# A change to a kernel

A Trainium2 kernel in Tile. Each change is traced through the code before it is run; then its result is given, and at the end why.

## The inputs

From the reference program:

~~~python
D_MODEL = 2048
BATCH = 1
SEQ = 256
DEPTH = 1
N_DIFF_HEADS = 8
DIFF_QK_DIM = 64
DIFF_V_DIM = 2 * DIFF_QK_DIM
N_DSA_HEADS = 8
DSA_HEAD_DIM = 128
N_IDX_HEADS = 16
IDX_DIM = 64
INDEX_TOPK = 256
D_FF = ((8 * D_MODEL // 3 + 255) // 256) * 256
ROPE_THETA = 500000.0
ROPE_FRACTION = 4
Q_BLOCK = 128
ADA_CHUNKS = 6
RMS_EPS = 1e-6
DIFF_Q = N_DIFF_HEADS * 2 * DIFF_QK_DIM
DIFF_K = N_DIFF_HEADS * 2 * DIFF_QK_DIM
DIFF_V = N_DIFF_HEADS * DIFF_V_DIM
DSA_Q = N_DSA_HEADS * DSA_HEAD_DIM
DSA_K = DSA_HEAD_DIM
DSA_V = DSA_HEAD_DIM
IDX_Q = N_IDX_HEADS * IDX_DIM
IDX_K = IDX_DIM
IDX_W = N_IDX_HEADS
PROJ_SIZES = (DIFF_Q, DIFF_K, DIFF_V, DSA_Q, DSA_K, DSA_V, IDX_Q, IDX_K, IDX_W)
PROJ_TOTAL = sum(PROJ_SIZES)
MIX_WIDTH = DIFF_V + N_DSA_HEADS * DSA_HEAD_DIM
kernel_name = "hybrid_diffattn_dsa_swiglu_adaln"
_drawn_inputs = setup_inputs
def setup_inputs(seed: int = 0) -> dict:
    key = jax.random.key(seed)
    ks = jax.random.split(key, 20)
    f32 = jnp.float32
    def nrm(k, shape, scale):
        return jax.random.normal(k, shape, f32) * scale
    def gain(k, shape):
        return 1.0 + 0.05 * jax.random.normal(k, shape, f32)
    x = jax.random.normal(ks[0], (BATCH, SEQ, D_MODEL), f32)
    c = jax.random.normal(ks[1], (BATCH, D_MODEL), f32)
    offset = jax.random.randint(ks[2], (BATCH, 1), 0, 1024, dtype=jnp.int32)
    positions = (jnp.arange(SEQ, dtype=jnp.int32)[None, :] + offset).astype(jnp.int32)
    return {
        "x": x,
        "c": c,
        "positions": positions,
        "w_ada": nrm(ks[3], (DEPTH, D_MODEL, ADA_CHUNKS * D_MODEL), 0.5 * D_MODEL ** -0.5),
        "b_ada": nrm(ks[4], (DEPTH, ADA_CHUNKS * D_MODEL), 0.02),
        "g_attn_pre": gain(ks[5], (DEPTH, D_MODEL)),
        "g_attn_post": gain(ks[6], (DEPTH, D_MODEL)),
        "g_ffn_pre": gain(ks[7], (DEPTH, D_MODEL)),
        "g_ffn_post": gain(ks[8], (DEPTH, D_MODEL)),
        "w_in": nrm(ks[9], (DEPTH, D_MODEL, PROJ_TOTAL), D_MODEL ** -0.5),
        "lambda_q1": nrm(ks[10], (DEPTH, DIFF_QK_DIM), 0.1),
        "lambda_k1": nrm(ks[11], (DEPTH, DIFF_QK_DIM), 0.1),
        "lambda_q2": nrm(ks[12], (DEPTH, DIFF_QK_DIM), 0.1),
        "lambda_k2": nrm(ks[13], (DEPTH, DIFF_QK_DIM), 0.1),
        "g_diff_sub": gain(ks[14], (DEPTH, DIFF_V_DIM)),
        "w_o": nrm(ks[15], (DEPTH, MIX_WIDTH, D_MODEL), MIX_WIDTH ** -0.5),
        "w_gate": nrm(ks[16], (DEPTH, D_MODEL, D_FF), D_MODEL ** -0.5),
        "w_up": nrm(ks[17], (DEPTH, D_MODEL, D_FF), D_MODEL ** -0.5),
        "w_down": nrm(ks[18], (DEPTH, D_FF, D_MODEL), D_FF ** -0.5),
    }
def setup_inputs(seed=0):
    import zlib
    import numpy as np
    out = dict(_drawn_inputs(seed))
    spreads = {}
    factors = {'g_attn_post': 3.584,
     'g_ffn_pre': 2.887,
     'g_ffn_post': 3.92,
     'lambda_q1': 8.0,
     'lambda_q2': 2.864,
     'g_diff_sub': 4.143}
    for name, (base, spread) in spreads.items():
        noise = np.random.default_rng([zlib.crc32(name.encode()), seed]).standard_normal(out[name].shape)
        drawn = base * np.exp(spread * noise) if base else spread * noise
        out[name] = __import__('jax').numpy.asarray(drawn.astype(out[name].dtype))
    for name, factor in factors.items():
        out[name] = (out[name] * factor).astype(out[name].dtype)
    return out
~~~

## The kernel

This version passes the check below.

~~~python
import math
from contextlib import ExitStack
import numpy as np
import concourse.bacc as _bacc
import concourse.bass as bass
import concourse.tile as tile
from concourse import mybir
from concourse.bass_utils import run_bass_kernel_spmd as _run
from concourse.masks import make_identity
from concourse._compat import with_exitstack
F32 = mybir.dt.float32
F32R = mybir.dt.float32r
I32 = mybir.dt.int32
BF16 = mybir.dt.bfloat16
AF = mybir.ActivationFunctionType
ALU = mybir.AluOpType
AX = mybir.AxisListType
PSUM = bass.MemoryType.PSUM
P = 128
S = 256
T = 2
D = 2048
KT = D // P
NPROJ = 5456
DFF = 5632
EPS = 1e-6
NEG = -(2.0 ** 100)
TOPK = min(256, S // 4)
C_DQ, C_DK, C_DV, C_SQ, C_SK, C_SV, C_IQ, C_IK, C_IW = (
    0, 1024, 2048, 3072, 4096, 4224, 4352, 5376, 5440)
LAM_INIT = 0.8 - 0.6 * math.exp(-0.3 * 0)
IDX_SCALE = (16 ** -0.5) * (64 ** -0.5)
INV_FREQ = [float(np.float32(500000.0 ** (-(2 * i) / 32.0))) for i in range(16)]
TWO_PI = 2.0 * math.pi
GROUPS = (1, 1, 2, 4, 8)
GA_DVE = (2, 3)
F_DVE = (2,)
A_DVE = ()
X_AT = (512, 1024, 2048)
PIN = True
RATE = (1, 1, 1, 2)
ATT = 1
FRATE = 2
RAW = 6
WB = 3
AHEAD = 3
GF_EVERY = 2
NSPLIT = 2
NCOLS = 113
CW1 = 6.28125
CW2 = 0.0019350051879882812
CW3 = TWO_PI - CW1 - CW2
class Packed:
    def __init__(self, flat):
        self.flat, self.at, self.loads = flat, 0, []
    def take(self, k0, nk, c0, n):
        a, self.at = self.at, self.at + P * nk * n
        self.loads.append((a, k0, nk, c0, n))
        return self.flat[a:self.at].rearrange("(p k n) -> p k n", k=nk, n=n)
    def lay_out(self, w):
        o = np.empty(w.size, w.dtype)
        assert self.at == w.size
        for a, k0, nk, c0, n in self.loads:
            v = w[k0 * P:(k0 + nk) * P, c0:c0 + n].reshape(nk, P, n)
            o[a:a + P * nk * n] = v.transpose(1, 0, 2).reshape(-1)
        return o
@with_exitstack
def layer(ctx, tc, x, vecs, positions, w_ada, b_ada, g_attn_post, g_ffn_post, w_in, lambda_q1,
          lambda_k1, lambda_q2, lambda_k2, w_o, w_gate, w_up, w_down, out):
    nc = tc.nc
    PE, DVE, ACT, POOL, SP = nc.tensor, nc.vector, nc.scalar, nc.gpsimd, nc.sync
    uid = [0]
    def nm(s):
        uid[0] += 1
        return f"{s}{uid[0]}"
    const = ctx.enter_context(tc.tile_pool(name="const", bufs=1))
    wp = ctx.enter_context(tc.tile_pool(name="wp", bufs=1))
    big = ctx.enter_context(tc.tile_pool(name="big", bufs=1))
    mmp = ctx.enter_context(tc.tile_pool(name="mmp", bufs=4, space=PSUM))
    trp = ctx.enter_context(tc.tile_pool(name="trp", bufs=3, space=PSUM))
    adp = ctx.enter_context(tc.tile_pool(name="adp", bufs=1, space=PSUM))
    def mm_bank():
        return mmp.tile([P, 512], F32, tag="mm", name=nm("mm"))
    def tr_bank():
        return trp.tile([P, 512], F32, tag="tr", name=nm("tr"))
    def ct(shape, name, dt=F32):
        return const.tile(shape, dt, tag=name, name=name)
    ident = ct([P, P], "ident")
    make_identity(nc, ident)
    ones = ct([P, P], "ones")
    POOL.memset(ones, 1.0)
    nhalf = ct([P, 8], "nhalf")
    POOL.memset(nhalf, -0.5)
    M = ct([P, 384], "mask")
    POOL.memset(M, 0.0)
    for c0 in (0, 256):
        POOL.affine_select(out=M[:, c0:c0 + P], in_=M[:, c0:c0 + P], pattern=[[-1, P]],
                           compare_op=ALU.is_ge, fill=NEG, base=0, channel_multiplier=1)
    warm = ct([P, 1], "warm")
    ACT.activation(warm, nhalf[:, 0:1], AF.Silu)
    sel = ct([P, 2], "sel")
    for i in range(2):
        DVE.tensor_reduce(sel[:, i:i + 1], ident[:, i::32], axis=AX.X, op=ALU.add)
    cols = ct([P, NCOLS], "cols")
    SP.dma_start(cols, vecs)
    pos_i = ct([P, T], "pos_i", I32)
    ACT.dma_start(pos_i, positions[0].rearrange("(t p) -> p t", p=P))
    class Halves:
        def __init__(self, name, nk):
            self.parts = [big.tile([P, nk, S], F32R, tag=f"big{i}", name=nm(name)) for i in range(2)]
        def __getitem__(self, at):
            return self.parts[at[1]][(at[0],) + at[2:]]
    xs = big.tile([P, T, D], F32, tag="big0", name="xs")
    xT = big.tile([P, KT, S], F32, tag="big1", name="xT")
    xd = x[0].rearrange("(t p) d -> p t d", p=P)
    for t in range(T):
        SP.dma_start(xs[:, t], xd[:, t])
    gA, bA, gF, bF = cols[:, 16:32], cols[:, 32:64], cols[:, 64:80], cols[:, 80:112]
    csil = ct([P, KT], "csil")
    ACT.activation(csil, cols[:, 0:16], AF.Silu)
    c33 = ct([P, KT, 33], "c33")
    POOL.memset(c33, 0.0)
    DVE.tensor_copy(c33[:, :, 1], csil)
    def rstd(o, ss, n, width, eng=DVE):
        t_ = const.tile([P, n], F32, tag=f"rs{n}", name=nm("rs"), bufs=2)
        eng.tensor_scalar(t_, ss, 1.0 / width, EPS, op0=ALU.mult, op1=ALU.add)
        POOL.tensor_tensor(o, t_, nhalf[:, :n], op=ALU.pow)
    def wload(rows, k0, nk, c0, n, more=None, pin=False):
        raw = wp.tile([P, 2048], F32, tag="raw", name=nm("raw"), bufs=RAW)
        rv = raw[:, :nk * n].rearrange("p (k n) -> p k n", n=n)
        SP.dma_start(rv, rows.take(k0, nk, c0, n))
        parts = {}
        for a in range(0, nk, 2):
            m = min(2, nk - a)
            step = min(n, 1024 // m)
            for b in range(0, n, step):
                w = min(step, n - b)
                if more is not None and a + m == nk:
                    hi = more.tile([P, 1024], F32R, tag="xhi", name=nm("xhi"))
                    lo = more.tile([P, 1024], F32R, tag="xlo", name=nm("xlo"))
                else:
                    hi = wp.tile([P, 1024], F32R, tag="whi", name=nm("whi"), bufs=WB)
                    lo = wp.tile([P, 1024], F32R, tag="wlo", name=nm("wlo"), bufs=WB)
                hv = hi[:, :m * w].rearrange("p (k n) -> p k n", n=w)
                lv = lo[:, :m * w].rearrange("p (k n) -> p k n", n=w)
                src = rv[:, a:a + m, b:b + w]
                made = [ACT.activation(hv, src, AF.Copy),
                        DVE.tensor_tensor(lv, src, hv.bitcast(F32), op=ALU.subtract)]
                if pin:
                    for i in made:
                        tc.keep_in_program_order(i)
                for i in range(m):
                    for q in range(0, w, 512):
                        e = min(q + 512, w)
                        parts[k0 + a + i, (b + q) // 512] = (hv[:, i, q:e], lv[:, i, q:e])
        return parts
    def mm3(ps, L, lk, t, whi, wlo, start, stop, pin=False):
        hi, lo = L[:, 0, lk, t * P:(t + 1) * P], L[:, 1, lk, t * P:(t + 1) * P]
        i = PE.matmul(ps, lhsT=hi, rhs=whi, start=start, stop=False)
        if pin:
            tc.keep_in_program_order(i)
        PE.matmul(ps, lhsT=hi, rhs=wlo, start=False, stop=False)
        PE.matmul(ps, lhsT=lo, rhs=whi, start=False, stop=stop)
    modA = ct([P, 2, KT], "modA")
    modF = ct([P, 2, KT], "modF")
    units, loaded, used, after = [], [0], [0], []
    def ada_block(col0s, n, on_pe, finish, brow=None):
        st = {}
        kk = 2048 // n
        nu = KT // kk
        nb = len(col0s)
        def new_acc(b):
            st["acc", b] = wp.tile([P, 512], F32, tag="aacc", name=nm("aacc"), bufs=2)
        def load(b, u):
            if u == 0 and brow is not None and (b == 0 or not on_pe):
                new_acc(b)
                if not on_pe:
                    POOL.memset(st["acc", b], 0.0)
                SP.dma_start(st["acc", b][0:1], brow)
            raw = wp.tile([P, 2048], F32, tag="raw", name=nm("raw"), bufs=RAW)
            st[b, u] = raw.rearrange("p (k n) -> p k n", n=n)
            SP.dma_start(st[b, u], w_ada.take(u * kk, kk, col0s[b], n))
        def use(b, u):
            if u == 0 and b == 0 and on_pe:
                st["ps"] = adp.tile([P, 512], F32, tag="ad", name=nm("ad"))
            if u == 0 and brow is None and not on_pe:
                new_acc(b)
            for i in range(kk):
                k = u * kk + i
                w = st[b, u][:, i, :]
                if on_pe:
                    j = k % 4
                    extra = brow is not None and j == 0
                    PE.matmul(st["ps"][32 * j:32 * j + 32, :n], lhsT=c33[:, k, 1 - b:33 - b], rhs=w,
                              start=(b == 0 and k < 4), stop=(b == nb - 1 and k >= 12 and not extra),
                              tile_position=(0, 32 * j))
                    continue
                acc = st["acc", b][:, :n]
                if k == 0 and brow is None:
                    DVE.tensor_scalar(acc, w, csil[:, 0:1], None, op0=ALU.mult)
                else:
                    DVE.scalar_tensor_tensor(acc, w, csil[:, k:k + 1], acc, op0=ALU.mult, op1=ALU.add)
            if u == nu - 1 and b == nb - 1:
                if on_pe:
                    if brow is None:
                        new_acc(0)
                    acc = st["acc", 0]
                    if brow is not None:
                        PE.matmul(st["ps"][0:32, :n], lhsT=ident[0:1, 0:32], rhs=acc[0:1, :n],
                                  start=False, stop=True, tile_position=(0, 0))
                    ACT.activation(acc[:, :n], st["ps"][:, :n], AF.Copy)
                    after.append(lambda: finish([acc]))
                else:
                    after.append(lambda: finish([st["acc", b] for b in range(nb)]))
        for b in range(nb):
            for u in range(nu):
                units.append((lambda b=b, u=u: load(b, u), lambda b=b, u=u: use(b, u)))
    def ada_loads():
        while loaded[0] < min(len(units), used[0] + AHEAD):
            units[loaded[0]][0]()
            loaded[0] += 1
    def ada_finish():
        while after:
            after.pop(0)()
    def ada_step(n=1):
        for _ in range(n):
            ada_finish()
            ada_loads()
            if used[0] < len(units):
                units[used[0]][1]()
                used[0] += 1
        ada_loads()
    def ada_until(n):
        if used[0] < n:
            ada_step(n - used[0])
        ada_finish()
    def ada_cols(dst, chunk, bcol, g, col, n, on_pe):
        m, k0 = n // P, col // P
        def finish(accs):
            ps = tr_bank()
            for i in range(m):
                if len(accs) == 1:
                    PE.matmul(ps[:, 2 * i:2 * i + 2], lhsT=accs[0][:, i * P:(i + 1) * P], rhs=sel,
                              start=True, stop=True)
                else:
                    for b in range(2):
                        PE.matmul(ps[:, 2 * i + b:2 * i + b + 1], lhsT=accs[b][:, i * P:(i + 1) * P],
                                  rhs=ones[:, 0:1], start=True, stop=True)
            d = dst[:, :, k0:k0 + m]
            DVE.tensor_tensor(d, ps[:, :2 * m].rearrange("p (m b) -> p b m", b=2),
                              bcol.rearrange("p (b k) -> p b k", b=2)[:, :, k0:k0 + m], op=ALU.add)
            DVE.scalar_tensor_tensor(d[:, 1], d[:, 1], 1.0, g[:, k0:k0 + m], op0=ALU.add, op1=ALU.mult)
        ada_block([chunk * D + col, (chunk + 1) * D + col], n, on_pe, finish)
    def ada_gate(G, chunk, col, on_pe):
        c0 = chunk * D + col
        def finish(accs):
            ps = tr_bank()
            PE.matmul(ps, lhsT=ones, rhs=accs[0], start=True, stop=True)
            DVE.tensor_tensor(G[:, col:col + 512], ps, G[:, col:col + 512], op=ALU.mult)
        ada_block([c0], 512, on_pe, finish, b_ada[0:1, c0:c0 + 512])
    ssx = ct([P, T], "ssx")
    rx = ct([P, T], "rx")
    for t in range(T):
        ACT.activation(xT[:, 8 * t:8 * t + 8], xs[:, t].rearrange("p (k q) -> p k q", q=S), AF.Square, accum_out=ssx[:, t:t + 1])
    rstd(rx, ssx, T, D)
    msx = ct([P, T], "msx")
    DVE.tensor_scalar(msx, ssx, 1.0 / D, EPS, op0=ALU.mult, op1=ALU.add)
    st3 = ct([P, T, 3, 5], "st3")
    POOL.memset(st3, 0.0)
    POOL.memset(st3[:, :, 0, 4:5], EPS)
    def x_tiles(k0):
        for t in range(T):
            xc = xs[:, t, k0 * P:(k0 + 4) * P]
            DVE.tensor_scalar(xc, xc, rx[:, t:t + 1], None, op0=ALU.mult)
            tr = tr_bank()
            for i in range(4):
                PE.transpose(tr[:, i * P:(i + 1) * P], xs[:, t, (k0 + i) * P:(k0 + i + 1) * P], ident)
            ACT.activation(xT[:, k0:k0 + 4, t * P:(t + 1) * P],
                           tr.rearrange("p (k q) -> p k q", k=4), AF.Copy)
    x_tiles(0)
    def make_h(H, src, mod, k, qs=slice(0, S), lk=None, on_act=True):
        lk = k if lk is None else lk
        n = qs.stop - qs.start
        hf = wp.tile([P, S], F32, tag="hf", name=nm("hf"), bufs=2)
        hi, lo = H[:, 0, lk, qs], H[:, 1, lk, qs]
        if on_act:
            ACT.activation(hf[:, :n], src, AF.Identity, bias=mod[:, 0, k:k + 1], scale=mod[:, 1, k:k + 1])
            ACT.activation(hi, hf[:, :n], AF.Copy)
        else:
            ACT.activation(hi, src, AF.Identity, bias=mod[:, 0, k:k + 1], scale=mod[:, 1, k:k + 1])
            DVE.tensor_scalar(hf[:, :n], src, mod[:, 1, k:k + 1], mod[:, 0, k:k + 1],
                              op0=ALU.mult, op1=ALU.add)
        DVE.tensor_tensor(lo, hf[:, :n], hi.bitcast(F32), op=ALU.subtract)
    ph1 = ExitStack()
    pp = ph1.enter_context(tc.tile_pool(name="pp", bufs=1))
    PR = pp.tile([P, T, NPROJ], F32, tag="PR", name="PR")
    Hs = {}
    def group_h(gi, k0, nk):
        if gi % 2:
            H = big.tile([P, 2, max(GROUPS[1::2]), S], F32R, tag="big0", name=nm("h"))
        else:
            H = pp.tile([P, 2, max(GROUPS[0::2]), S], F32R, tag="h0", name=nm("h"))
        for k in range(nk):
            make_h(H, xT[:, k0 + k, :], modA, k0 + k, lk=k)
        Hs[gi] = H
    lam_t = ct([P, 2], "lam_t")
    nlam = ct([P, 1], "nlam")
    def rope(t, c0, heads, d):
        rot = d // 4
        f = rot // 2
        n = heads * rot
        xv = PR[:, t, c0:c0 + heads * d].rearrange("p (h d) -> p h d", d=d)[:, :, :rot] \
            .rearrange("p h (s f) -> p h s f", s=2)
        cst, snt = (cs8, sn8) if f == 8 else (cs, sn)
        m1 = pp.tile([P, P], F32, tag="rp1", name=nm("rp1"), bufs=1)
        m2 = pp.tile([P, P], F32, tag="rp2", name=nm("rp2"), bufs=1)
        v1 = m1[:, :n].rearrange("p (h s f) -> p h s f", s=2, f=f)
        v2 = m2[:, :n].rearrange("p (h s f) -> p h s f", s=2, f=f)
        DVE.tensor_tensor(v1, xv, cst[:, t, None, None, :].to_broadcast([P, heads, 2, f]), op=ALU.mult)
        for s in range(2):
            DVE.tensor_tensor(v2[:, :, s, :], xv[:, :, 1 - s, :],
                               snt[:, t, s, None, :].to_broadcast([P, heads, f]), op=ALU.mult)
        DVE.tensor_tensor(xv, v1, v2, op=ALU.add)
    score = pp.tile([P, 384], F32, tag="score", name="score")
    nsel = pp.tile([P, 384], F32, tag="nsel", name="nsel")
    iwS = pp.tile([P, T, 16], F32, tag="iwS", name="iwS")
    ikT = pp.tile([P, S], F32, tag="ikT", name="ikT")
    skT = pp.tile([P, S], F32, tag="skT", name="skT")
    SEG = (slice(0, 128), slice(128, 384))
    acc_started = [False]
    def idx_keys():
        ik2 = pp.tile([P, T, 2, 64], F32, tag="on", name="ik2", bufs=2)
        tr = tr_bank()
        for t in range(T):
            src = PR[:, t, C_IK:C_IK + 64]
            DVE.tensor_copy(ik2[:, t], src[:, None, :].to_broadcast([P, 2, 64]))
            DVE.tensor_scalar(iwS[:, t], PR[:, t, C_IW:C_IW + 16], IDX_SCALE, None, op0=ALU.mult)
            PE.transpose(tr[:, t * P:(t + 1) * P], ik2[:, t].rearrange("p a b -> p (a b)"), ident)
        DVE.tensor_copy(ikT, tr[:, :S])
    def to_T(dst_cols):
        tr = tr_bank()
        for i, (t, c0) in enumerate(dst_cols):
            PE.transpose(tr[:, i * P:(i + 1) * P], PR[:, t, c0:c0 + P], ident)
        n = len(dst_cols) * P
        o = pp.tile([P, 512], F32, tag="qT", name=nm("qT"), bufs=2)
        ACT.activation(o[:, :n], tr[:, :n], AF.Copy)
        return o
    def idx_pairs(p0):
        st = {}
        def s0():
            st["q"] = to_T([(0, C_IQ + p0 * P), (1, C_IQ + p0 * P),
                            (0, C_IQ + (p0 + 1) * P), (1, C_IQ + (p0 + 1) * P)])
        def pair(j):
            sc = [tr_bank() for _ in range(2)]
            for t in range(T):
                for i in range(2):
                    r = slice(64 * i, 64 * i + 64)
                    PE.matmul(sc[i][:, SEG[t]], lhsT=st["q"][r, (2 * j + t) * P:(2 * j + t + 1) * P],
                              rhs=ikT[r, :P * (t + 1)], start=True, stop=True)
            for i in range(2):
                rl = pp.tile([P, 384], F32, tag="pT", name=nm("rl"), bufs=2)
                ACT.activation(rl, sc[i][:, :384], AF.Relu)
                h = 2 * (p0 + j) + i
                for t in range(T):
                    w = iwS[:, t, h:h + 1]
                    if not acc_started[0]:
                        DVE.tensor_scalar(score[:, SEG[t]], rl[:, SEG[t]], w, None, op0=ALU.mult)
                    else:
                        DVE.scalar_tensor_tensor(score[:, SEG[t]], rl[:, SEG[t]], w,
                                                 score[:, SEG[t]], op0=ALU.mult, op1=ALU.add)
                acc_started[0] = True
        return [s0, lambda: pair(0), lambda: pair(1)]
    jobs, newjobs, active = [], [], []
    def attn_step(admit=1):
        for _ in range(admit):
            if jobs:
                active.append(jobs.pop(0))
        for j in list(active):
            j.pop(0)()
            if not j:
                active.remove(j)
    def top_k():
        m8 = pp.tile([P, T, 8], F32, tag="m8", name="m8")
        def head():
            tr = tr_bank()
            for t in range(T):
                PE.transpose(tr[:, t * P:(t + 1) * P], PR[:, t, C_SK:C_SK + P], ident)
            DVE.tensor_copy(skT, tr[:, :S])
            DVE.tensor_tensor(score, score, M, op=ALU.add)
        def rounds(r0):
            for r in range(r0, r0 + 2):
                for t in range(T):
                    src = (score if r == 0 else nsel)[:, SEG[t]]
                    DVE.max(m8[:, t], src)
                    DVE.match_replace(nsel[:, SEG[t]], m8[:, t], src, NEG)
        def tail():
            DVE.tensor_tensor(nsel, nsel, score, op=ALU.is_equal)
            DVE.tensor_scalar(nsel, nsel, NEG, None, op0=ALU.mult)
        return [head] + [lambda r=r: rounds(r) for r in range(0, TOPK // 8, 2)] + [tail]
    mixT = [None]
    mixed = set()
    def scores(mms):
        sc = [tr_bank() for _ in range(2)]
        for t in range(T):
            for i in range(2):
                l, r = mms(i, t)
                PE.matmul(sc[i][:, SEG[t]], lhsT=l, rhs=r, start=True, stop=True)
        return sc
    def softmax_parts(sc, mask, scale):
        s = pp.tile([P, 2, 384], F32, tag="sc", name=nm("s"), bufs=2)
        mn = pp.tile([P, 2, T], F32, tag="mx", name=nm("mx"), bufs=2)
        l = pp.tile([P, 2, T], F32, tag="l", name=nm("l"), bufs=2)
        for i in range(2):
            for t in range(T):
                DVE.tensor_tensor_reduce(out=s[:, i, SEG[t]], in0=sc[i][:, SEG[t]], in1=mask[:, SEG[t]],
                                         scale=-scale, scalar=2.0 ** 120, op0=ALU.add, op1=ALU.min,
                                         accum_out=mn[:, i, t:t + 1])
            for t in range(T):
                ACT.activation(s[:, i, SEG[t]], s[:, i, SEG[t]], AF.Exp, scale=-1.0,
                               bias=mn[:, i, t:t + 1], accum_out=l[:, i, t:t + 1])
        return s, l
    def p_T(s2d):
        tr = tr_bank()
        for i in range(3):
            PE.transpose(tr[:, i * P:(i + 1) * P], s2d[:, i * P:(i + 1) * P], ident)
        o = pp.tile([P, 384], F32, tag="pT", name=nm("pT"), bufs=2)
        ACT.activation(o, tr[:, :384], AF.Copy)
        return o
    def dsa_pair(j):
        mt = mixT[0]
        c0 = C_SQ + 2 * j * P
        st = {}
        def s0():
            st["q"] = to_T([(0, c0), (1, c0), (0, c0 + P), (1, c0 + P)])
        def s1():
            qT = st["q"]
            sc = scores(lambda i, t: (qT[:, (2 * i + t) * P:(2 * i + t + 1) * P], skT[:, :P * (t + 1)]))
            st["s"], st["l"] = softmax_parts(sc, nsel, 128 ** -0.5)
        def s2():
            s, l = st["s"], st["l"]
            DVE.reciprocal(l, l)
            for i in range(2):
                for t in range(T):
                    ACT.activation(s[:, i, SEG[t]], s[:, i, SEG[t]], AF.Copy, scale=l[:, i, t:t + 1])
            st["p"] = [p_T(s[:, i]) for i in range(2)]
        def s3():
            o = tr_bank()
            v0, v1 = PR[:, 0, C_SV:C_SV + P], PR[:, 1, C_SV:C_SV + P]
            for i in range(2):
                pT, b = st["p"][i], 256 * i
                PE.matmul(o[:, b:b + P], lhsT=v0, rhs=pT[:, 0:128], start=True, stop=True)
                PE.matmul(o[:, b + P:b + 256], lhsT=v0, rhs=pT[:, 128:256], start=True, stop=False)
                PE.matmul(o[:, b + P:b + 256], lhsT=v1, rhs=pT[:, 256:384], start=False, stop=True)
            k = 8 + 2 * j
            ov = o.rearrange("p (k q) -> p k q", k=2)
            ACT.activation(mt[:, 0, k:k + 2, :], ov, AF.Copy)
            DVE.tensor_tensor(mt[:, 1, k:k + 2, :], ov, mt[:, 0, k:k + 2, :].bitcast(F32),
                              op=ALU.subtract)
            mixed.update((k, k + 1))
        return [s0, s1, s2, s3]
    def diff_head(h):
        mt = mixT[0]
        cq, ck, cv = C_DQ + h * P, C_DK + h * P, C_DV + h * P
        st = {}
        def s0():
            st["qk"] = to_T([(0, cq), (1, cq), (0, ck), (1, ck)])
        def s1():
            qk = st["qk"]
            sc = scores(lambda i, t: (qk[64 * i:64 * i + 64, t * P:(t + 1) * P],
                                      qk[64 * i:64 * i + 64, 256:256 + P * (t + 1)]))
            st["s"], st["l"] = softmax_parts(sc, M, 64 ** -0.5)
        def s2():
            s, l = st["s"], st["l"]
            rl = st["rl"] = pp.tile([P, 2, T], F32, tag="rcp", name=nm("rcp"), bufs=4)
            DVE.reciprocal(rl, l)
            w = pp.tile([P, T], F32, tag="w", name=nm("w"), bufs=2)
            DVE.scalar_tensor_tensor(w, l[:, 0, :], nlam, rl[:, 1, :], op0=ALU.mult, op1=ALU.mult)
            for t in range(T):
                DVE.scalar_tensor_tensor(s[:, 0, SEG[t]], s[:, 1, SEG[t]], w[:, t:t + 1],
                                         s[:, 0, SEG[t]], op0=ALU.mult, op1=ALU.add)
            st["a"] = p_T(s[:, 0])
        def s3():
            aT, rl = st["a"], st["rl"]
            v0, v1 = PR[:, 0, cv:cv + P], PR[:, 1, cv:cv + P]
            o = tr_bank()
            PE.matmul(o[:, 0:P], lhsT=aT[:, 0:128], rhs=v0, start=True, stop=True)
            PE.matmul(o[:, P:256], lhsT=aT[:, 128:256], rhs=v0, start=True, stop=False)
            PE.matmul(o[:, P:256], lhsT=aT[:, 256:384], rhs=v1, start=False, stop=True)
            on = st["on"] = pp.tile([P, T, P], F32, tag="on", name=nm("on"), bufs=2)
            ss = pp.tile([P, T], F32, tag="ss", name=nm("ss"), bufs=2)
            for t in range(T):
                ACT.activation(on[:, t], o[:, t * P:(t + 1) * P], AF.Square, scale=rl[:, 0, t:t + 1],
                               accum_out=ss[:, t:t + 1])
            rs = pp.tile([P, T], F32, tag="rsd", name=nm("rsd"), bufs=2)
            rstd(rs, ss, T, P)
            POOL.tensor_tensor(rs, rs, rl[:, 0, :], op=ALU.mult)
            for t in range(T):
                ACT.activation(on[:, t], o[:, t * P:(t + 1) * P], AF.Copy, scale=rs[:, t:t + 1])
        def s4():
            tr = tr_bank()
            for t in range(T):
                PE.transpose(tr[:, t * P:(t + 1) * P], st["on"][:, t], ident)
            ACT.activation(mt[:, 0, h, :], tr[:, :S], AF.Copy, scale=g08)
            DVE.scalar_tensor_tensor(mt[:, 1, h, :], tr[:, :S], g08, mt[:, 0, h, :].bitcast(F32),
                                     op0=ALU.mult, op1=ALU.subtract)
            mixed.add(h)
        return [s0, s1, s2, s3, s4]
    Ga = big.tile([P, D], F32, tag="Ga", name="Ga")
    def attend(ci):
        c0 = ci * 512
        for t in range(T):
            if ci == 10:
                rope(t, C_IQ + 12 * 64, 5, 64)
            elif ci == 9:
                rope(t, C_IQ + 4 * 64, 8, 64)
            elif ci == 8:
                rope(t, C_IQ, 4, 64)
                rope(t, C_SK, 1, 128)
            elif ci in (6, 7):
                rope(t, c0, 4, 128)
            elif ci < 4:
                rope(t, c0, 8, 64)
        if ci == 10:
            idx_keys()
            newjobs.append(idx_pairs(6))
        elif ci == 9:
            newjobs.extend([idx_pairs(2), idx_pairs(4)])
        elif ci == 8:
            newjobs.extend([idx_pairs(0), top_k()])
        elif ci in (6, 7):
            newjobs.extend([dsa_pair(2 * (ci - 6) + j) for j in range(2)])
        elif ci in (2, 3):
            newjobs.extend([diff_head(4 * (ci - 2) + j) for j in range(4)])
    g08 = ct([P, 1], "g08")
    DVE.tensor_scalar(g08, cols[:, 112:113], 1.0 - LAM_INIT, None, op0=ALU.mult)
    invf = ct([P, 16], "invf")
    for i in range(16):
        POOL.memset(invf[:, i:i + 1], INV_FREQ[i])
    posf = ct([P, T], "posf")
    DVE.tensor_copy(posf, pos_i)
    ang = ct([P, T, 16], "ang")
    for t in range(T):
        DVE.tensor_scalar(ang[:, t], invf, posf[:, t:t + 1], None, op0=ALU.mult)
    turn_i = ct([P, T, 16], "turn_i", I32)
    turn = ct([P, T, 16], "turn")
    DVE.tensor_scalar(turn, ang, 1.0 / TWO_PI, None, op0=ALU.mult)
    DVE.tensor_copy(turn_i, turn)
    DVE.tensor_copy(turn, turn_i)
    for cw in (CW1, CW2, CW3):
        DVE.scalar_tensor_tensor(ang, turn, -cw, ang, op0=ALU.mult, op1=ALU.add)
    for sgn in (1.0, -1.0):
        DVE.tensor_scalar(turn, ang, sgn * math.pi, sgn * -TWO_PI,
                          op0=ALU.is_gt if sgn > 0 else ALU.is_lt, op1=ALU.mult)
        DVE.tensor_tensor(ang, ang, turn, op=ALU.add)
    DVE.tensor_scalar(ang, ang, 3.1415925, -3.1415925, op0=ALU.min, op1=ALU.max)
    sn = ct([P, T, 2, 16], "sn")
    cs = ct([P, T, 16], "cs")
    ACT.activation(sn[:, :, 1, :], ang, AF.Sin)
    ACT.activation(cs, ang, AF.Sin, scale=0.5)
    DVE.tensor_scalar(sn[:, :, 0, :], sn[:, :, 1, :], -1.0, None, op0=ALU.mult)
    DVE.tensor_tensor(cs, cs, cs, op=ALU.mult)
    DVE.tensor_scalar(cs, cs, -2.0, 1.0, op0=ALU.mult, op1=ALU.add)
    sn8 = ct([P, T, 2, 8], "sn8")
    cs8 = ct([P, T, 8], "cs8")
    DVE.tensor_copy(sn8.rearrange("p t s f -> p (t s) f"),
                    sn.rearrange("p t s f -> p (t s) f")[:, :, ::2])
    DVE.tensor_copy(cs8, cs[:, :, ::2])
    sizes = GROUPS
    need, k0 = [], 0
    for gi, nk in enumerate(sizes):
        k = k0
        while k < k0 + nk:
            w = next(w for w in (4, 2, 1) if w <= k0 + nk - k)
            ada_cols(modA, 0, bA, gA, k * P, w * P, k not in A_DVE)
            k += w
        need.append(len(units))
        k0 += nk
    order = (0, 2, 4, 10, 9, 8, 1, 3, 5, 6, 7)
    while used[0] < need[0]:
        units[used[0]][0]()
        units[used[0]][1]()
        used[0] += 1
    loaded[0] = used[0]
    ada_finish()
    group_h(0, 0, sizes[0])
    for b in range(4):
        ada_gate(Ga, 2, b * 512, b not in GA_DVE)
    need_ga = len(units)
    for b in range(4):
        ada_cols(modF, 3, bF, gF, b * 512, 512, b not in F_DVE)
        if b == 1:
            need_f1 = len(units)
    need_f2 = len(units)
    k0 = 0
    for gi, nk in enumerate(sizes):
        first, last = gi == 0, gi == len(sizes) - 1
        if last:
            mixT[0] = Halves("mixT", KT)
            tc.keep_in_program_order(SP.dma_start(Ga, g_attn_post[0].partition_broadcast(P)))
        if gi == 2:
            lamv = wp.tile([P, 4, 64], F32, tag="hf", name="lamv", bufs=2)
            for i, lv in enumerate((lambda_q1, lambda_k1, lambda_q2, lambda_k2)):
                tc.keep_in_program_order(SP.dma_start(lamv[:, i, :], lv[0].partition_broadcast(P)))
        if gi == 3:
            for i in range(2):
                DVE.tensor_tensor(lamv[:, 2 * i], lamv[:, 2 * i], lamv[:, 2 * i + 1], op=ALU.mult)
                DVE.tensor_reduce(lam_t[:, i:i + 1], lamv[:, 2 * i], axis=AX.X, op=ALU.add)
            ACT.activation(lam_t, lam_t, AF.Exp)
            DVE.scalar_tensor_tensor(nlam, lam_t[:, 1:2], -LAM_INIT, lam_t[:, 0:1],
                                     op0=ALU.add, op1=ALU.subtract)
        W = {1: 2048, 2: 1024}.get(nk, 512)
        spans = [(c, min(W, NPROJ - c)) for c in range(0, NPROJ, W)]
        if last:
            spans = [(512 * ci, min(512, NPROJ - 512 * ci)) for ci in order]
        blocks = [(si, a) for si in range(len(spans)) for a in range(k0, k0 + nk, 4)]
        ns = len(blocks)
        banks = {}
        for bi, (si, a) in enumerate(blocks):
            s0, sw = spans[si]
            tl = wload(w_in, a, min(4, k0 + nk - a), s0, sw, pin=first and bi == 0 and PIN)
            for b in range(0, sw, 512):
                c0, n = s0 + b, min(512, sw - b)
                if a == k0:
                    banks[c0] = [mm_bank() for _ in range(T)]
                for k in range(a, min(a + 4, k0 + nk)):
                    whi, wlo = tl[k, b // 512]
                    for t in range(T):
                        mm3(banks[c0][t][:, :n], Hs[gi], k - k0, t, whi, wlo, k == k0, k == k0 + nk - 1)
                if a + 4 < k0 + nk:
                    continue
                if first and c0 in X_AT:
                    x_tiles(4 + 4 * X_AT.index(c0))
                for t in range(T):
                    dst = PR[:, t, c0:c0 + n]
                    if first:
                        ACT.activation(dst, banks[c0][t][:, :n], AF.Copy)
                    else:
                        DVE.tensor_tensor(dst, banks[c0][t][:, :n], dst, op=ALU.add)
                if last:
                    attend(c0 // 512)
            if last:
                ada_step(RATE[bi % len(RATE)])
                for _ in range(ATT):
                    attn_step()
                jobs.extend(newjobs)
                newjobs.clear()
            else:
                lo_, hi_ = need[gi], need[gi + 1]
                goal = lo_ + -(-(hi_ - lo_) * (bi + 1) // max(1, ns - 2))
                if used[0] < min(goal, hi_):
                    ada_step(min(goal, hi_) - used[0])
                elif bi == ns - 2:
                    ada_until(hi_)
                    group_h(gi + 1, k0 + nk, sizes[gi + 1])
        k0 += nk
    mt = mixT[0]
    ry = ct([P, T], "ry")
    def post(bank, t, ci, G, ss, dst, prev=None, stay=False):
        cs_ = slice(ci * 512, ci * 512 + 512)
        src = bank
        if prev is not None:
            DVE.tensor_tensor(dst[:, t, cs_], bank, dst[:, t, cs_], op=ALU.add)
            src = dst[:, t, cs_]
        j = tr_bank()
        ACT.activation(j, src, AF.Square, accum_out=ss[:, t, ci:ci + 1])
        DVE.tensor_tensor(bank if stay else dst[:, t, cs_], src, G[:, cs_], op=ALU.mult)
    def post_attn(bank, t, ci):
        cs_ = slice(ci * 512, ci * 512 + 512)
        j = tr_bank()
        ACT.activation(j, bank, AF.Square, scale=D ** -0.5, accum_out=st3[:, t, 0, ci:ci + 1])
        DVE.tensor_tensor(y[:, t, cs_], bank, Ga[:, cs_], op=ALU.mult)
        j2 = ph2.tile([P, 512], F32, tag="sil", name=nm("j2"), bufs=3)
        DVE.tensor_tensor_reduce(out=j2, in0=y[:, t, cs_], in1=x1[:, t, cs_], scale=2.0 / D, scalar=0.0,
                                 op0=ALU.mult, op1=ALU.add, accum_out=st3[:, t, 1, ci:ci + 1])
        ACT.activation(j, y[:, t, cs_], AF.Square, scale=D ** -0.5, accum_out=st3[:, t, 2, ci:ci + 1])
    def tail_pair(rows, L, kbase, nk, cs, banks, side, done):
        blocks = [(a, ci) for a in range(0, nk - 4, 4) for ci in cs]
        for a, ci in blocks:
            for (k, _), (whi, wlo) in wload(rows, kbase + a, 4, ci * 512, 512).items():
                for t in range(T):
                    mm3(banks[ci, t], *L(k - kbase), t, whi, wlo, k == kbase, False)
            side()
        tl = {ci: wload(rows, kbase + nk - 4, 4, ci * 512, 512, ph2 if ci == cs[1] else None)
              for ci in cs}
        for t in range(T):
            for ci in cs:
                for (k, _), (whi, wlo) in tl[ci].items():
                    mm3(banks[ci, t], *L(k - kbase), t, whi, wlo, k == kbase, k == kbase + nk - 1,
                        pin=True)
            done[0](t)
        for t in range(T):
            done[1](t)
    def side():
        ada_step(1)
        for _ in range(ATT):
            attn_step()
    def need_mix(ks):
        while not mixed.issuperset(ks):
            attn_step()
    banks = {(ci, t): mm_bank() for ci in (0, 1) for t in range(T)}
    for a in (0, 4, 8, 12):
        need_mix(range(a, a + 4))
        for ci in (0, 1):
            for (k, _), (whi, wlo) in wload(w_o, a, 4, ci * 512, 512).items():
                for t in range(T):
                    mm3(banks[ci, t], mt, k, t, whi, wlo, k == 0, k == KT - 1)
            side()
    while jobs or active:
        attn_step()
    ph1.close()
    ph2 = ctx.enter_context(tc.tile_pool(name="ph2", bufs=1))
    x1 = ph2.tile([P, T, D], F32, tag="x1", name="x1")
    for t in range(T):
        tc.keep_in_program_order(SP.dma_start(x1[:, t], xd[:, t]))
    y = ph2.tile([P, T, D], F32, tag="y", name="y")
    ada_until(need_ga)
    for ci in (0, 1):
        for t in range(T):
            post_attn(banks[ci, t], t, ci)
    H2 = ph2.tile([P, 2, KT, S], F32R, tag="h2", name="h2")
    sst = ct([P, T], "sst")
    mean = ct([P, T, 3], "mean")
    r1 = ct([P, T], "r1")
    dg = [ph2.tile([P, P], F32, tag=f"dg{t}", name=f"dg{t}") for t in range(T)]
    def h2_tiles(t, k0, k1):
        qs = slice(t * P, (t + 1) * P)
        for k in range(k0, k1, 4):
            tr = tr_bank()
            for i in range(4):
                PE.matmul(tr[:, i * P:(i + 1) * P], lhsT=x1[:, t, (k + i) * P:(k + i + 1) * P],
                          rhs=dg[t], start=True, stop=True)
            for i in range(0, 4, 2):
                hf = wp.tile([P, S], F32, tag="hf", name=nm("hf"), bufs=2)
                for j in range(2):
                    src, kk = tr[:, (i + j) * P:(i + j + 1) * P], k + i + j
                    sc, sh = modF[:, 1, kk:kk + 1], modF[:, 0, kk:kk + 1]
                    if j:
                        ACT.activation(hf[:, P:], src, AF.Identity, bias=sh, scale=sc)
                    else:
                        DVE.tensor_scalar(hf[:, :P], src, sc, sh, op0=ALU.mult, op1=ALU.add)
                hi, lo = (H2[:, h, k + i:k + i + 2, qs] for h in range(2))
                hv = hf.rearrange("p (k q) -> p k q", k=2)
                ACT.activation(hi, hv, AF.Copy)
                DVE.tensor_tensor(lo, hv, hi.bitcast(F32), op=ALU.subtract)
    def residual(t):
        for ci in (2, 3):
            post_attn(banks[ci, t], t, ci)
        DVE.tensor_reduce(mean[:, t], st3[:, t], axis=AX.X, op=ALU.add)
        rt = ry[:, t:t + 1]
        POOL.tensor_tensor(rt, mean[:, t, 0:1], nhalf[:, 0:1], op=ALU.pow)
        m = mean[:, t, 1:2]
        DVE.scalar_tensor_tensor(m, mean[:, t, 2:3], rt, m, op0=ALU.mult, op1=ALU.add)
        tc.keep_in_program_order(
            DVE.scalar_tensor_tensor(m, m, rt, msx[:, t:t + 1], op0=ALU.mult, op1=ALU.add))
        POOL.tensor_tensor(r1[:, t:t + 1], m, nhalf[:, 0:1], op=ALU.pow)
        POOL.tensor_scalar(dg[t], ident, r1[:, t:t + 1], None, op0=ALU.mult)
        for h in range(2):
            hs = slice(1024 * h, 1024 * h + 1024)
            tc.keep_in_program_order(
                DVE.scalar_tensor_tensor(x1[:, t, hs], y[:, t, hs], rt, x1[:, t, hs], op0=ALU.mult, op1=ALU.add))
    def first_half(t):
        if t == 0:
            ada_until(need_f1)
        h2_tiles(t, 0, 8)
    banks = {(ci, t): mm_bank() for ci in (2, 3) for t in range(T)}
    tail_pair(w_o, lambda k: (mt, k), 0, KT, (2, 3), banks, side, (residual, first_half))
    Gf = big.tile([P, D], F32, tag="Ga", name="Gf")
    tc.keep_in_program_order(SP.dma_start(Gf, g_ffn_post[0].partition_broadcast(P)))
    ssf = ct([P, T, 4], "ssf")
    NG = (4, 4, 3)
    fc = 0
    for gi, ng in enumerate(NG):
        gT = Halves("gT", 16)
        def gslot(k):
            return gT, k
        parts = {}
        if gi == 0:
            part = [ph2.tile([P, 8, 512], F32, tag="y", name="part"),
                    ph2.tile([P, 8, 512], F32, tag="part", name="part2") if NSPLIT > 2 else None]
            for lc in range(NSPLIT):
                for wi, w in enumerate((w_gate, w_up)):
                    banks = [mm_bank() for _ in range(T)]
                    for a in range(0, 8, 4):
                        tl = wload(w, a, 4, lc * 512, 512)
                        for t in range(T):
                            for (k, _), (whi, wlo) in tl.items():
                                mm3(banks[t], H2, k, t, whi, wlo, k == 0, k == 7)
                        if used[0] < need_f2:
                            ada_step(min(FRATE, need_f2 - used[0]))
                    for t in range(T):
                        pt = parts[lc, wi, t] = part[lc // 2][:, 4 * (lc % 2) + 2 * wi + t, :]
                        ACT.activation(pt, banks[t], AF.Copy)
            ada_until(need_f2)
            for t in range(T):
                h2_tiles(t, 8, 16)
            for b in range(4):
                ada_gate(Gf, 5, b * 512, False)
        for lc in range(ng):
            c0 = fc * 512
            sil = []
            for wi, w in enumerate((w_gate, w_up)):
                banks = [mm_bank() for _ in range(T)]
                first = 8 if (lc, wi, 0) in parts else 0
                for a in range(first, KT, 4):
                    for (k, _), (whi, wlo) in wload(w, a, 4, c0, 512).items():
                        for t in range(T):
                            mm3(banks[t], H2, k, t, whi, wlo, k == first, k == KT - 1)
                    if (lc > 0 or gi) and (a // 4) % GF_EVERY == 0:
                        ada_step()
                for t in range(T):
                    src = banks[t]
                    if first:
                        src = parts[lc, wi, t]
                        DVE.tensor_tensor(src, banks[t], src, op=ALU.add)
                    if wi == 0:
                        s_ = ph2.tile([P, 512], F32, tag="sil", name=nm("sil"), bufs=3)
                        ACT.activation(s_, src, AF.Silu)
                        sil.append(s_)
                    else:
                        DVE.tensor_tensor(sil[t], src, sil[t], op=ALU.mult)
                        tr = tr_bank()
                        for i in range(4):
                            PE.transpose(tr[:, i * P:(i + 1) * P], sil[t][:, i * P:(i + 1) * P], ident)
                        g, k = gslot(4 * lc)
                        qs = slice(t * P, (t + 1) * P)
                        tv = tr.rearrange("p (k q) -> p k q", k=4)
                        ACT.activation(g[:, 0, k:k + 4, qs], tv, AF.Copy)
                        DVE.tensor_tensor(g[:, 1, k:k + 4, qs], tv,
                                          g[:, 0, k:k + 4, qs].bitcast(F32), op=ALU.subtract)
            fc += 1
        if gi == 0:
            ff = ph2.tile([P, T, D], F32, tag="y", name="ff")
        def partial(bank, t, ci):
            dst = ff[:, t, ci * 512:ci * 512 + 512]
            if gi == 0:
                ACT.activation(dst, bank, AF.Copy)
            else:
                DVE.tensor_tensor(dst, bank, dst, op=ALU.add)
        kbase = (fc - ng) * 4
        nk = ng * 4
        last = gi == len(NG) - 1
        for ci in range(2 if last else 4):
            banks = [mm_bank() for _ in range(T)]
            for a in range(0, nk, 4):
                for (k, _), (whi, wlo) in wload(w_down, kbase + a, 4, ci * 512, 512).items():
                    g, gk = gslot(k - kbase)
                    for t in range(T):
                        mm3(banks[t], g, gk, t, whi, wlo, k == kbase, k == kbase + nk - 1)
            for t in range(T):
                if not last:
                    partial(banks[t], t, ci)
                else:
                    post(banks[t], t, ci, Gf, ssf, ff, prev=True)
    od = out[0].rearrange("(t p) d -> p t d", p=P)
    def out_block(t, ci):
        cs_ = slice(ci * 512, ci * 512 + 512)
        DVE.scalar_tensor_tensor(ff[:, t, cs_], banks[ci, t] if ci > 1 else ff[:, t, cs_], ry[:, t:t + 1],
                                 x1[:, t, cs_], op0=ALU.mult, op1=ALU.add)
        SP.dma_start(od[:, t, cs_], ff[:, t, cs_])
    def finish_out(t):
        for ci in (2, 3):
            post(banks[ci, t], t, ci, Gf, ssf, ff, prev=True, stay=True)
            if t:
                out_block(0, ci)
        DVE.tensor_reduce(sst[:, t:t + 1], ssf[:, t], axis=AX.X, op=ALU.add)
        rstd(ry[:, t:t + 1], sst[:, t:t + 1], 1, D)
        for ci in range(4 if t else 2):
            out_block(t, ci)
    banks = {(ci, t): mm_bank() for ci in (2, 3) for t in range(T)}
    tail_pair(w_down, gslot, kbase, nk, (2, 3), banks, lambda: None, (finish_out, lambda t: None))
NAMES = ("x", "vecs", "positions", "w_ada", "b_ada", "g_attn_post", "g_ffn_post", "w_in",
         "lambda_q1", "lambda_k1", "lambda_q2", "lambda_k2", "w_o", "w_gate", "w_up", "w_down")
PACKED = ("w_ada", "w_in", "w_o", "w_gate", "w_up", "w_down")
def kernel(**inputs):
    b = inputs["b_ada"][0]
    rows = [inputs["c"][0], inputs["g_attn_pre"][0], b[:4096], inputs["g_ffn_pre"][0], b[6144:10240],
            inputs["g_diff_sub"][0]]
    inputs["vecs"] = np.concatenate([np.asarray(r) for r in rows]).reshape(NCOLS, P).T
    arrays = {n: np.ascontiguousarray(inputs[n]) for n in NAMES}
    nc = _bacc.Bacc("TRN2", target_bir_lowering=False, num_devices=1)
    args = {}
    for n, a in arrays.items():
        shape = (a.size,) if n in PACKED else a.shape
        ap = nc.dram_tensor(f"in_{n}_dram", shape, mybir.dt.from_np(a.dtype), kind="ExternalInput").ap()
        args[n] = Packed(ap) if n in PACKED else ap
    o = nc.dram_tensor("out_0_dram", (1, S, D), F32, kind="ExternalOutput").ap()
    with tile.TileContext(nc, schedule_with_timeline_sim=True) as tc:
        layer(tc, *args.values(), o)
    for n in PACKED:
        arrays[n] = args[n].lay_out(arrays[n][0])
    r = _run(nc, [{f"in_{n}_dram": a for n, a in arrays.items()}], core_ids=[0])
    return r.results[0]["out_0_dram"]
~~~

## The check

Each version is built for the chip and then run in the instruction-level simulator with its race detector on. The run must end, and the outputs must be finite and agree with the reference within bounds. A version can fail by a data race, a semaphore race, a deadlock, NaN or inf, wrong values, a read of memory that it has not written, or a refusal by the build. The simulator fills memory that was never written with NaN and refuses most reads of bytes that still belong to an earlier tile. Tile gives a tile its slot at its first write; tiles of one tag take their slots in the order in which the code first writes them, while other ready work may be reordered; a deadlock over slots is found when the kernel is built.

## Change 1, to the kernel above

~~~diff
--- before.py
+++ after.py
@@ -674,17 +674,17 @@
                                  op0=ALU.mult, op1=ALU.add, accum_out=st3[:, t, 1, ci:ci + 1])
         ACT.activation(j, y[:, t, cs_], AF.Square, scale=D ** -0.5, accum_out=st3[:, t, 2, ci:ci + 1])
     def tail_pair(rows, L, kbase, nk, cs, banks, side, done):
-        blocks = [(a, ci) for a in range(0, nk - 4, 4) for ci in cs]
-        for a, ci in blocks:
+        blocks = [(a, ci) for a in range(0, nk, 4) for ci in cs]
+        for a, ci in blocks[:-3]:
             for (k, _), (whi, wlo) in wload(rows, kbase + a, 4, ci * 512, 512).items():
                 for t in range(T):
                     mm3(banks[ci, t], *L(k - kbase), t, whi, wlo, k == kbase, False)
             side()
-        tl = {ci: wload(rows, kbase + nk - 4, 4, ci * 512, 512, ph2 if ci == cs[1] else None)
-              for ci in cs}
+        tl = [(ci, wload(rows, kbase + a, 4, ci * 512, 512, ph2 if i == 2 else None))
+              for i, (a, ci) in enumerate(blocks[-3:])]
         for t in range(T):
-            for ci in cs:
-                for (k, _), (whi, wlo) in tl[ci].items():
+            for ci, ws in tl:
+                for (k, _), (whi, wlo) in ws.items():
                     mm3(banks[ci, t], *L(k - kbase), t, whi, wlo, k == kbase, k == kbase + nk - 1,
                         pin=True)
             done[0](t)
~~~

### Trace

1. The diff, hunk by hunk, all inside `tail_pair`.
 - `blocks` now spans `range(0, nk, 4)`, and the main loop runs over `blocks[:-3]`. This alters which wloads go through the ordinary path (tags raw, whi, wlo) and how often `side()` is called.
 - `tl` changes from a dict of two wloads to a list of three `(ci, parts)` pairs. Only `i == 2` gets `ph2` (tags xhi, xlo).
 - The final loop walks `for ci, ws in tl` inside `for t in range(T)`. It touches `banks[ci, t]` and the `start` and `stop` flags.

2. Block lists. For w_o, nk=16, so there are 8 blocks: (0,2),(0,3),(4,2),(4,3),(8,2),(8,3),(12,2),(12,3). The first five go through the loop, and the last three are (8,3),(12,2),(12,3). For w_down at the last gi, ng=3 and nk=12, giving 6 blocks: three in the loop and (4,3),(8,2),(8,3) held. Order and coverage equal the old order, so `rows.take` is called with the same sequence of pieces and `lay_out` still meets `assert self.at == w.size`.

3. Do the accumulation flags stay right? Bank (2,t) starts at (0,2), k==kbase, and ends at (12,2), k=15, with `stop` from `k == kbase + nk - 1`. Bank (3,t) gets k=0..7 in the loop with stop False, then k=8..11 from the first held entry and k=12..15 from the third. Start is set only at k==kbase, which the loop handles. Each k appears once per bank, so the sums are unchanged.

4. Does one `side()` fewer starve anything? Old loop: 3×2=6 calls; new: 5 for w_o. `first_half` calls `ada_until(need_f1)` and `ada_until(need_f2)` comes later, so missing ada units are made up before their results are read. Attention jobs were drained by `while jobs or active` before this point. For w_down, `side` is an empty lambda. This closes.

5. Raw slots. Each wload takes one raw tile, `bufs=RAW`=6. Three held loads read raw only through their own ACT and DVE splits, so no raw tile needs to stay live until the matmuls. Not a limit by itself.

6. Split tiles per wload, with nk=4 and n=512. `for a in range(0, nk, 2)` gives a=0 and a=2; m=2, step=min(512,512)=512, so b=0 only. That is two hi and two lo tiles per wload. `more` serves only where `a + m == nk`, i.e. the second pair of the load that receives it.
 - Old: two loads, 4 pairs, one in ph2, so 3 in wp. `WB = 3` was exactly enough.
 - New: three loads, 6 pairs. Name them A1,A2 for (8,3), B1,B2 for (12,2), C1,C2 for (12,3). C2 is in ph2, leaving A1,A2,B1,B2,C1: five whi tiles and five wlo tiles on 3 slots each.

7. Can five tiles pass through three slots here? It depends on when A1 is last read. The final loop at t=0 reads A1,A2,B1,B2,C1,C2; then at t=1 it reads A1 again. A1's release depends on all its accessors, so it includes the t=1 `matmul(ps, lhsT=hi, rhs=whi ...)`. With A1,A2,B1 in the three slots, the ACT write of B2's `hv` waits for a slot, and the earliest freed is A1's (or A2's or B1's, which are also read at t=1).

8. Could the t=1 matmuls on A1 be moved ahead of the t=0 matmuls on B2, since banks (2,0) and (3,1) are different accumulators? The data alone would allow it. But the call passes `pin=True`, and `mm3` then does `tc.keep_in_program_order(i)` on the first matmul of every k. The t=1 pinned matmul on A1 follows the t=0 pinned matmul on B2 in program order. Even `done[0](0)`, traced between the passes, is not needed for the cycle.

9. The cycle in w_o: B2's `ACT.activation(hv, src, AF.Copy)` waits for a whi slot; each of A1, A2 and B1 is released only after its t=1 matmul; those are pinned behind the t=0 matmul on B2; that matmul reads B2. wlo has the same shape. No freedom in ACT or DVE order breaks it, because same-tag tiles are first written in code order. Earlier whi tiles of the loop are released normally and add no fourth slot.

10. Remaining place: xhi and xlo in ph2 are made once per `tail_pair` call, as before, so space does not grow. The second call's tiles reuse the slots after the first call's matmuls. The w_down call would repeat the five-on-three problem.

11. Weighing: flags, packing and side work hold; the slot count does not. Five wp tiles must be live together in three slots, with the pinned order closing the cycle on every schedule. The expected failure is a slot deadlock found while the kernel is built, at the w_o tail, before any value is computed.

Verdict before the run: it deadlocks (chance of passing: 3 in 100).

### Result

The version deadlocked.

~~~text
DeadlockException: Deadlock detected!
Tile Gf_4306 (needed by I-4307, InstDMACopy from kernel.py::768) is waiting for a slot of tag 'Ga' of pool 'big' (bufs=1); all of that tag's slots are held by Ga_147.
Tile whi832_4109 (needed by I-4111, InstActivation from kernel.py::147) is waiting for a slot of tag 'whi' of pool 'wp' (bufs=3); all of that tag's slots are held by whi825_4095, whi827_4099, whi830_4105.
Tile aacc892_4497 (needed by I-4498, InstActivation from kernel.py::211) is waiting for a slot of tag 'aacc' of pool 'wp' (bufs=2); all of that tag's slots are held by aacc767_3763, aacc804_3966.
Tile raw895_4503 (needed by I-4504, InstDMACopy from kernel.py::131) is waiting for a slot of tag 'raw' of pool 'wp' (bufs=6); all of that tag's slots are held by raw829_4103, raw834_4113, raw864_4314, raw872_4361, raw881_4411, raw887_4455.
If the tiles on a line above must be live at the same time, raise bufs= for their tag or give some of them another tag.
  line 887, in kernel: with tile.TileContext(nc, schedule_with_timeline_sim=True) as tc:
~~~

## Trying a fix

Step 7 found this fault. On the message's `whi` line, whi825 and whi827 are A1 and A2, whi830 is B1, and whi832 is the blocked B2. Two further pairs need 16 KiB, more than the roughly 3 to 4 KiB left in SBUF, so storage must be reused. The h2 slot is idle at both tails.

~~~diff
--- before.py
+++ after.py
@@ -137,6 +137,5 @@
                 w = min(step, n - b)
                 if more is not None and a + m == nk:
-                    hi = more.tile([P, 1024], F32R, tag="xhi", name=nm("xhi"))
-                    lo = more.tile([P, 1024], F32R, tag="xlo", name=nm("xlo"))
+                    hi, lo = more[:, 0], more[:, 1]
                 else:
                     hi = wp.tile([P, 1024], F32R, tag="whi", name=nm("whi"), bufs=WB)
@@ -681,5 +680,6 @@
                     mm3(banks[ci, t], *L(k - kbase), t, whi, wlo, k == kbase, False)
             side()
-        tl = [(ci, wload(rows, kbase + a, 4, ci * 512, 512, ph2 if i == 2 else None))
+        held = ph2.tile([P, 6, 1024], F32R, tag="h2", name=nm("held"))
+        tl = [(ci, wload(rows, kbase + a, 4, ci * 512, 512, held[:, 2 * i:2 * i + 2]))
               for i, (a, ci) in enumerate(blocks[-3:])]
         for t in range(T):
~~~

A1, B1 and C1 use the three whi and wlo slots; A2, B2 and C2 use 24 KiB of the 32 KiB h2 slot. H2 is first written after both w_o passes and last read before the w_down tail, so neither use closes a cycle. Dropping xhi and xlo saves 8 KiB. The risk is H2's tile() call preceding held's although held is written first; slots follow first writes. The message's Ga, aacc and raw waits should be consequences. Chance of passing: 85 in 100.

The patched version passed the check.

The run passes, which confirms that six pairs fit: three in `wp` and three in `held`, for both `tail_pair` calls. It was not run on a chip. The patch cures the fault for the check and keeps three loads held. It adds two waits: H2's first write now waits for the last use of `held`, and the w_down splits into `held` wait for the last gate and up matmuls on H2.

## Why change 1 failed

The rule is that tiles which a later pass rereads must all fit in their tag's `bufs` when pinned order keeps the rereads behind the uses of the tiles not yet placed. It follows from a slot being freed only after all of its tile's accessors, and from `pin=True` in the final loop. Before the change, two held loads put three pairs in `wp`, exactly `WB`.

On a chip. The build stops while the instructions are being ordered, so no program exists and nothing reaches a chip.

The trace in hindsight. Steps 6 to 9 decided it: five pairs on three slots, closed by the pinned t=1 order. The message confirms the `whi` side; `wlo` is not listed, so "wlo has the same shape" rests on the code. Step 5 left `raw` as no limit; the six held `raw` tiles in the message are likely a consequence of the stop. The failing version stopped before step 10's repeat in the w_down call could be seen. In the patched version that call uses `held` as well, and the pass shows that neither call runs short. The pass also answers the risk that the forecast named: H2's earlier `tile()` call did no harm.

To carry over. When a change keeps more loads live across a loop that rereads them, count the tiles each load makes per tag against `bufs`, and check whether pinned order forbids the rereads from running early.
